# A change to a kernel

A Trainium2 kernel in Tile. Each change is traced through the code before it is run; then its result is given, and at the end why.

## The inputs

From the reference program:

~~~python
D_MODEL = 1024
BATCH = 1
SEQ = 512
DEPTH = 2
CTX_LEN = 256
GRID_W = 64
EPS = 1e-6
NEG_INF = -1e30
GLA_HEADS = 6
GLA_DK = 32
GLA_DV = 64
GLA_LOWRANK = 16
GLA_TAU = 16.0
GLA_CHUNK = 16
ROPE_BASE = 10000.0
SC_WIDTH = 256
SC_GROUPS = 4
NA_HEADS = 6
NA_DH = 64
NA_WIN_ROWS = 8
NA_WIN_COLS = 16
FFN_DIM = 2816
GLA_QK = GLA_HEADS * GLA_DK
GLA_V = GLA_HEADS * GLA_DV
NA_W = NA_HEADS * NA_DH
MIX_WIDTH = GLA_V + SC_WIDTH + NA_W
IN_SPLIT = (GLA_QK, GLA_QK, GLA_V, GLA_LOWRANK, GLA_LOWRANK, GLA_V,
            SC_WIDTH, SC_WIDTH, SC_WIDTH, NA_W, NA_W, NA_W)
IN_WIDTH = 2 * GLA_QK + 2 * GLA_V + 2 * GLA_LOWRANK + 3 * SC_WIDTH + 3 * NA_W
DEPTH_2 = 1
HEAD_DIM = 64
Q_BLOCK = 128
A_HEADS = 4
A_PATTERNS = ((128, 1), (512, 4), (2048, 16))
A_GROUPS = 3
A_WIDTH = A_HEADS * HEAD_DIM
B_HEADS = 4
B_WIDTH = B_HEADS * HEAD_DIM
IDX_HEADS = 4
IDX_DIM = 64
TOPK_MAX = 256
C_HEADS = 4
C_WIDTH = C_HEADS * HEAD_DIM
C_LORA_W = 32
C_LORA_A = 32
C_LORA_G = 64
C_LORA_V = 16
def setup_inputs(seed=0):
    out = dict(first_inputs(seed))
    for name, value in second_inputs(seed + 1).items():
        if name != "x":
            out[name + "_2"] = value
    return out
def setup_inputs(seed=0):
    import zlib
    import numpy as np
    out = dict(_drawn_inputs(seed))
    spreads = {}
    factors = {'gla_bg_fw': 8.0,
     'gla_bg_bw': 8.0,
     'gla_norm_g': 2.813,
     'sc_conv_b': 3.597,
     'na_rpb': 51.031,
     'ffn_conv_b': 2.854}
    for name, (base, spread) in spreads.items():
        noise = np.random.default_rng([zlib.crc32(name.encode()), seed]).standard_normal(out[name].shape)
        drawn = base * np.exp(spread * noise) if base else spread * noise
        out[name] = jnp.asarray(drawn.astype(out[name].dtype))
    for name, factor in factors.items():
        out[name] = (out[name] * factor).astype(out[name].dtype)
    return out
~~~

## The kernel

This version passes the check below. Parts that the changes do not touch are left out, as marked.

~~~python
import math
from contextlib import ExitStack
import numpy as np
import concourse.bacc as bacc
import concourse.bass as bass
import concourse.tile as tile
from concourse import bass_utils
from concourse import mybir
class Weave:
    HOP = 0.12
    def __init__(s, limits):
        s.tasks, s.lim = [], dict(limits)
        s.use = {r: 0 for r in limits}
        s.free = {e: 0.0 for e in "PAVGD"}
# ... lines 15 to 90 left out
        s.time = max(s.free.values())
cP, cA, cV, cG, cD, cN = (lambda c, e=e: (e, c) for e in "PAVGDN")
FT = mybir.dt.float32
FR = mybir.dt.float32r
# ... lines 95 to 116 left out
class K:
    def __init__(self, tc, ap, st):
        self.tc, self.nc, self.ap, self.st = tc, tc.nc, ap, st
        self.tab, self.since = None, []
    def pool(self, name, bufs=1, psum=False):
        if psum:
            return self.st.enter_context(self.tc.tile_pool(name=name, bufs=bufs, space=PSUM))
        return self.st.enter_context(self.tc.tile_pool(name=name, bufs=bufs))
# ... lines 125 to 129 left out
        return self.bp.tile(list(shape), FT, tag="g2", name="g2", bufs=NG2)
    def hl(self, i):
        return tuple(Tokens(x[:, i], c[:, i]) for x, c in zip(self.x2, self.hc))
# ... lines 133 to 168 left out
        (eng_lo or nc.vector).tensor_tensor(lo, x, hi.bitcast(FT), op=OP.subtract)
# ... lines 170 to 203 left out
    tiles = lambda *qs: [4 * q + i for i in range(4) for q in qs]
# ... lines 205 to 229 left out
def split_raw(k, raw, pool, tags, bufs):
    nc = k.nc
    n = raw.shape[1]
    hi, lo = (pool.tile([128, WN if pool is k.wpool else n], FR, tag=t, name=t, bufs=bufs)[:, :n] for t in tags)
# ... lines 234 to 236 left out
    nc.vector.tensor_tensor(lo, raw, hi.bitcast(FT), op=OP.subtract)
# ... lines 238 to 246 left out
def ada_piece(k, l, j):
    nc = k.nc
    both = None
    for h in range(2):
        src = k.ap["w_ada"][j, h]
        yield "+", "b", 1
        raw = [k.b3()[:, :512] for _ in range(2)]
# ... lines 254 to 324 left out
def norm_stats(k, x, sl, rs, after):
    nc = k.nc
    N = sl.stop - sl.start
    acc = [k.b3()[:, :N] for _ in range(2)]
# ... lines 329 to 339 left out
        ps = k.ps("at", [128, NL])[:, :n]
# ... lines 341 to 378 left out
class Gla:
# ... lines 380 to 448 left out
    def states(g):
        k, nc, V = g.k, g.k.nc, g.V
        W = (256, 256, 128)
        st = [[k.b3() for _ in range((6 * W[i]) // NT)] for i in range(3)]
# ... lines 453 to 577 left out
            tp = k.ps("at", [128, n, 128])
# ... lines 579 to 588 left out
        o = k.ps("at", [128, 128])
# ... lines 590 to 606 left out
        st = k.lpool.tile([128, 4, 2], FT, tag="nast", name="nast", bufs=4)
# ... lines 608 to 610 left out
            S[h] = k.ps("at", [128, 512])
# ... lines 612 to 640 left out
        S = k.ps("at", [128, 2, 256])
        for h in range(2):
            nc.tensor.matmul(S[:, h], qx[:, h], s.kk[p][:, CTX], start=True, stop=True)
        st = k.lpool.tile([128, 4, 2], FT, tag="nast", name="nast", bufs=4)
# ... lines 645 to 680 left out
        ps.append(k.ps("at", [128, NCX])[:M])
# ... lines 682 to 686 left out
        st, sp = i == 0, i == n - 1
# ... lines 688 to 695 left out
def dense_turns(k, src, kcs, xs, turns, M=128):
# ... lines 697 to 700 left out
    all_ = [p for t in turns for p in t[0]]
# ... lines 702 to 708 left out
        ps[1] = k.ps("at", [128, NCX])[:M]
    for j, (parts, waits, before, evac) in enumerate(turns):
# ... lines 711 to 721 left out
        if j == len(turns) - 1:
# ... lines 723 to 728 left out
def layer(k, w, l, x, xt, src):
# ... lines 730 to 791 left out
    def blk(j, ctx, evac, M=128):
        first = l == 0 and len(last) < 2
        if len(hn) > 1 and not last:
            turns = [([u], [t], None, evac if u[0] else None) for u, t in zip(full, hn)]
            t = w.add(dense_turns, k, k.ap["w_in_t"][l, j], range(8), h, turns, M, after=xt0[:7], bg=1)
# ... lines 797 to 801 left out
    g.Vt, a.Vt = ([k.b3() for _ in range(3)] for _ in range(2))
    om = [k.b3() for _ in range(8)]
# ... lines 804 to 893 left out
        tw.append(w.add(g.weights, c, after=gr + tc[n - 2:n - 1] * (n > 1), res=("g",)))
# ... lines 895 to 947 left out
    x = [k.b3() for _ in range(8)]
# ... lines 949 to 955 left out
    def closing(src, kcs, xs, q, waits, after, rate, first=None):
        done = [[None] * 8 for _ in units]
# ... lines 958 to 968 left out
        for m in range(8):
# ... lines 970 to 972 left out
            else:
                ev = plus(m, q, units[0])
                turns = [(units[0], [waits], None, marked(m, ev)), (units[1], (), last[7], plus(m, q, units[1]))]
                done[1][m] = w.add(lead, m, dense_turns(k, src(m), kcs, xs, turns), after=after(m), bg=1)
# ... lines 977 to 987 left out
    ys = [[None, None] for _ in range(22)]
# ... lines 989 to 997 left out
    def act(j):
# ... lines 999 to 1003 left out
        uh, ul = k.b3(FR), k.b3(FR)
# ... lines 1005 to 1010 left out
    for t, (j0, j1) in enumerate(((0, 8), (8, 15), (15, 22))):
        for j in range(j0, j1):
            pair = []
            for ab in range(2):
                dense_args = k, k.ap["ffn_up"][l, j, ab], range(8), h2
                if j == 0:
                    ev = [up(j, ab, u) for u in units] if upd else [None, up(j, ab)]
                    pair.append(w.add(dense_turns, *dense_args, [(u, [t], None, e) for u, t, e in zip(units, hn2, ev)], after=xw[:-1], bg=1))
                else:
                    pair.append(w.add(dense, *dense_args, upd, up(j, ab), 128, hn2, after=xw[:-1], bg=1))
                more(0.5)
            ut[j] = w.add(act, j, after=pair)
# ... lines 1023 to 1065 left out
def t2(k, shape=(128, 512), dt=FT):
    return k.b3p.tile(list(shape), dt, tag="t2", name="t2", bufs=k.NT2)
def t1(k, shape=(128, 256), dt=FT):
    return k.b2p.tile(list(shape), dt, tag="t1", name="t1", bufs=k.NT1)
def dense2(k, j, evac, halves=False):
# ... lines 1071 to 1074 left out
    for ts in (slice(0, 256), slice(256, 512)) if halves else (T4,):
        for kc in range(8):
            yield cP(0.32 if halves else 0.64)
            k.mm3([(ps[:, ts], ts)], tuple(t[:, kc:kc + 1] for t in w), [kc], k.x2, kc == 0, kc == 7)
# ... lines 1079 to 1081 left out
def values2(k, name, j, kcs, n, store):
    nc = k.nc
    xh, xl = k.x2
# ... lines 1085 to 1100 left out
class StageC:
# ... lines 1102 to 1126 left out
        ps = k.ps("at", [128, 512])
        nc.tensor.matmul(ps, k.c["lora"][:, i, p * 128:(p + 1) * 128], s.sm[6], start=True, stop=True)
        return ps
    def prepare(s, p):
# ... lines 1131 to 1162 left out
        ss = k.ps("at", [128, 512])
# ... lines 1164 to 1200 left out
        AX = [t2(k) for _ in range(4)]
# ... lines 1202 to 1222 left out
        bs = k.ps("at", [128, 512])
# ... lines 1224 to 1246 left out
        ps = k.ps("at", [128, 4, 128])
# ... lines 1248 to 1256 left out
        tp = k.ps("at", [128, 2, 128])
# ... lines 1258 to 1267 left out
            xp = k.ps("at", [128, 2, 128])
# ... lines 1269 to 1276 left out
            dp = k.ps("at", [128, 2, 2, 128])
# ... lines 1278 to 1296 left out
        tp = k.ps("at", [128, 4, 128])
# ... lines 1298 to 1308 left out
        ps = k.ps("at", [128, 4, 128])
# ... lines 1310 to 1316 left out
        mv = k.ps("at", [128, 2, 64])
# ... lines 1318 to 1330 left out
        ta = k.ps("at", [128, 2, 128])
# ... lines 1332 to 1339 left out
        ra = k.ps("at", [128, 4, 128])
# ... lines 1341 to 1371 left out
    def scan(s, p):
        k, nc, o = s.k, s.k.nc, s.o[p]
        St = [k.b2p.tile([128, 128], FT, tag="St", name="St", bufs=4) for _ in range(2)]
# ... lines 1375 to 1383 left out
                y = k.ps("at", [128, 2, 128])
# ... lines 1385 to 1407 left out
        mu = k.ps("at", [128, 512])
# ... lines 1409 to 1417 left out
        va = k.ps("at", [128, 512])
# ... lines 1419 to 1429 left out
def stage_vb(k):
    nc = k.nc
    k.vb = [t1(k) for _ in range(4)]
# ... lines 1433 to 1437 left out
class StageD:
    def __init__(s, k):
# ... lines 1440 to 1442 left out
        s.c = [{} for _ in range(4)]
# ... lines 1444 to 1467 left out
    def steps(s):
# ... lines 1469 to 1500 left out
        s.yo = [t2(k) for _ in range(2)]
# ... lines 1502 to 1623 left out
def padded(k, dst, n, order=False):
    nc = k.nc
    def evac(ps):
        dst[n] = [t2(k) for _ in range(2)]
# ... lines 1628 to 1644 left out
class StageA:
# ... lines 1646 to 1649 left out
    def values(s, g):
        k, nc = s.k, s.k.nc
        v = s.v[g] = [t1(k) for _ in range(4)]
# ... lines 1653 to 1659 left out
        s.v[g] = [t1(k) for _ in range(4)]
# ... lines 1661 to 1671 left out
        S1 = k.ps("at", [128, 2, 2, 128])
# ... lines 1673 to 1675 left out
            S0[h] = k.ps("at", [128, 512])
# ... lines 1677 to 1679 left out
        st = k.b2p.tile([128, 8, 2], FT, tag="st", name="st", bufs=6)
# ... lines 1681 to 1706 left out
        tp1 = k.ps("at", [128, 4, 128])
# ... lines 1708 to 1710 left out
            tp = k.ps("at", [128, 4, 128])
# ... lines 1712 to 1734 left out
class StageB:
# ... lines 1736 to 1739 left out
    def index(s, i):
# ... lines 1741 to 1763 left out
        for _ in range(16):
# ... lines 1765 to 1780 left out
        st = k.b2p.tile([128, 8, 2], FT, tag="st", name="st", bufs=6)
# ... lines 1782 to 1817 left out
class Merge:
# ... lines 1819 to 1828 left out
    def split(s):
        k = s.k
        s.x = [], []
        for i in range(2):
            h, l = t2(k, dt=FR), t2(k, dt=FR)
# ... lines 1834 to 1878 left out
class OutProj:
    def __init__(s, k, acc, x2d):
# ... lines 1881 to 1883 left out
        k.x1 = [[None] * 2 for _ in range(4)]
        s.st = [None] * 4
    def split(s, m):
        k, nc = s.k, s.k.nc
        h, l = (t[:, m] for t in k.x2)
# ... lines 1889 to 1892 left out
    def weights(s, h, q):
        k, nc = s.k, s.k.nc
        raw, = yield from load_raw(k, [k.ap["w2_out"][h, q]], 1024)
        for a in range(2):
            r = raw[:, a * 512:(a + 1) * 512]
            hi, lo = t2(k, dt=FR), t2(k, dt=FR)
# ... lines 1899 to 1909 left out
    def product(s, t, h):
        k, nc = s.k, s.k.nc
        mh, ml = k.x2
        ts = slice(t * 128, (t + 1) * 128)
        yield "+", "at", 1
        ps = k.ps("at", [128, 512])
# ... lines 1916 to 1931 left out
        st = s.st[t]
# ... lines 1933 to 1949 left out
            tp = k.ps("at", [128, 2, 128])
# ... lines 1951 to 1964 left out
    def add(s, w, parts, after):
        k, nc = s.k, s.k.nc
        def ln():
            yield cN(3.0)
            s.g, s.b = ([t1(k) for _ in range(4)] for _ in range(2))
# ... lines 1970 to 2009 left out
    V.tensor_tensor(le, bc(io[:, None, 128:160], 4, 32), bc(gs[:, :, None], 4, 32), op=OP.not_equal)
    V.scalar_tensor_tensor(le, le, -1e30, lg[:, :, 4:36], op0=OP.mult, op1=OP.add)
    m8 = R("m8r", 4, 8)
    ix = R("ix", 4, 8, dt=mybir.dt.uint32)
    for t in range(4):
        V.max(m8[:, t], le[:, t])
    for t in range(4):
        V.max_index(ix[:, t], m8[:, t], le[:, t])
    e = R("ex", 4, 2)
    V.tensor_copy(e, ix[:, :, 0:2])
    oh, one = R("oh", 4, 2, 32), R("oh2", 4, 32)
    V.tensor_tensor(oh, bc(io[:, None, None, 0:32], 4, 2, 32), bc(e[:, :, :, None], 4, 2, 32), op=OP.is_equal)
    V.tensor_tensor(one, oh[:, :, 0], oh[:, :, 1], op=OP.add)
    rp = k.ps("at", [128, 5, 32])
    flat = lambda x: x.rearrange("p a b -> p (a b)")
    nc.tensor.matmul(flat(rp[:, 0:4]), k.c["trist"], flat(one), start=True, stop=False)
    V.tensor_copy(pre[:, 1], one[:, 0])
    for t in range(1, 4):
        V.tensor_tensor(pre[:, t + 1], pre[:, t], one[:, t], op=OP.add)
    nc.tensor.matmul(flat(rp[:, 0:4]), k.c["ones"], flat(pre[:, 0:4]), start=False, stop=True)
    nc.tensor.matmul(rp[:, 4], k.c["ones"], pre[:, 4], start=True, stop=True)
    nx, suf = R("nx", 32), R("suf", 32)
    tmp, tm2, rj, xj, q, blk = R("tmp", 4, 2, 32), R("tm2", 4, 2, 32), R("rj", 4, 2), R("xj", 4, 2), R("q", 4, 2), R("blk", 4, 2)
    V.tensor_tensor(tmp, oh, bc(rp[:, 0:4, None, :], 4, 2, 32), op=OP.mult)
    V.tensor_reduce(rj, tmp, axis=AX.X, op=OP.add)
    V.tensor_scalar(q, rj, 1.0 / 64, -31.5 / 64, op0=OP.mult, op1=OP.add)
    V.tensor_scalar(q, q, MAGIC, -MAGIC, op0=OP.add, op1=OP.add)
    V.scalar_tensor_tensor(rj, q, -64.0, rj, op0=OP.mult, op1=OP.add)
    k.row = R("row", 4, 2)
    V.tensor_scalar(k.row, rj, 1.0, None, op0=OP.add)
    k.blk0, k.blk = R("blk0", 4, 2), blk
    V.scalar_tensor_tensor(k.blk0, q, 64.0, e, op0=OP.mult, op1=OP.add)
    ei = R("ei", 49)
    yield
    k.order(k.rows_made, V.tensor_scalar(nx, rp[:, 4], 1.0 / 64, -32.5 / 64, op0=OP.mult, op1=OP.add).ins)
    V.tensor_scalar(nx, nx, -0.25, MAGIC, op0=OP.max, op1=OP.add)
    V.tensor_scalar(nx, nx, -MAGIC, None, op0=OP.add)
    f = R("f", 4)
    V.tensor_reduce(f[:, 0:1], nx[:, EARLY:32], axis=AX.X, op=OP.max)
    V.scalar_tensor_tensor(nx[:, SWAP:SWAP + 1], f[:, 0:1], 0.0, nx[:, SWAP:SWAP + 1], op0=OP.is_equal, op1=OP.add)
    V.tensor_tensor_scan(suf[:, ::-1], k.c["ones"][:, 0:32], nx[:, ::-1], 0.0, op0=OP.mult, op1=OP.add)
    for i in (0, 8):
        cm = R("cm", 8, 32)
        V.tensor_tensor(cm, bc(suf[:, None, :], 8, 32), bc(io[:, i:i + 8, None], 8, 32), op=OP.is_gt)
        V.tensor_reduce(ei[:, i:i + 8], cm, axis=AX.X, op=OP.add)
    V.tensor_scalar(ei[:, 0:16], ei[:, 0:16], 1.0, 0.0, op0=OP.subtract, op1=OP.max)
    V.tensor_scalar(ei[:, 16:17], suf[:, 0:1], 1.0, None, op0=OP.subtract)
    V.tensor_scalar(f[:, 1:2], ei[:, 0:1], float(SWAP), None, op0=OP.subtract)
    V.tensor_scalar(f[:, 2:3], f[:, 1:2], -1.0, None, op0=OP.mult)
    V.tensor_scalar(ei[:, 17:49], io[:, 0:32], ei[:, 0:1], f[:, 2:3], op0=OP.is_equal, op1=OP.mult)
    V.tensor_tensor(ei[:, 17:49], ei[:, 17:49], io[:, 0:32], op=OP.add)
    V.tensor_copy(ei[:, 17 + SWAP:18 + SWAP], ei[:, 0:1])
    k.eid = R("eid", 49, dt=I32)
    V.tensor_copy(k.eid, ei)
    V.tensor_tensor(nx, suf, nx, op=OP.subtract)
    V.tensor_tensor(tm2, oh, bc(nx[:, None, None, :], 4, 2, 32), op=OP.mult)
    V.tensor_reduce(xj, tm2, axis=AX.X, op=OP.add)
    pl, p2 = R("pl", 4, 2), R("p2", 4, 2)
    V.tensor_scalar(pl, e, ei[:, 0:1], f[:, 2:3], op0=OP.is_equal, op1=OP.mult)
    V.tensor_scalar(p2, e, float(SWAP), f[:, 1:2], op0=OP.is_equal, op1=OP.mult)
    V.tensor_tensor(pl, pl, p2, op=OP.add)
    V.tensor_tensor(pl, pl, e, op=OP.add)
    V.tensor_tensor(xj, xj, q, op=OP.add)
    V.scalar_tensor_tensor(xj, xj, 31.0, pl, op0=OP.add, op1=OP.subtract)
    V.scalar_tensor_tensor(blk, q, 0.0, xj, op0=OP.is_gt, op1=OP.mult)
    V.tensor_tensor(blk, blk, pl, op=OP.add)
    sl = R("sl", 4, 2)
    V.scalar_tensor_tensor(sl, blk, 64.0, rj, op0=OP.mult, op1=OP.add)
    k.slot = R("slot", 4, 2, dt=I32)
    V.tensor_copy(k.slot, sl)
    gate, d = R("gate", 4, 2), R("dd", 4, 2)
    k.gate = gate
    V.tensor_reduce(gm, gt, axis=AX.X, op=OP.add)
    V.reciprocal(gm, gm)
    V.tensor_tensor(d[:, :, 0:1], m8[:, :, 1:2], m8[:, :, 0:1], op=OP.subtract)
    k.act(d[:, :, 0:1], d[:, :, 0:1], AF.Exp)
    V.tensor_scalar(d[:, :, 1:2], d[:, :, 0:1], 1.0, None, op0=OP.add)
    V.reciprocal(d[:, :, 1:2], d[:, :, 1:2])
    V.tensor_tensor(gate[:, :, 0:1], d[:, :, 1:2], gm[:, :, None], op=OP.mult)
    V.tensor_tensor(gate[:, :, 1:2], gate[:, :, 0:1], d[:, :, 0:1], op=OP.mult)
# ... lines 2090 to 2099 stand in the diff
        w = big(k)
        load = lambda w=w, j=j: k.nc.sync.dma_start(w, src(j, slice(0, 2048)))
        for c in range(4):
            out[4 * j + c] = w[:, c * 512:c * 512 + 512]
        loads.append(load) if j in late else load()
    return loads
PARTS = (0, 2, 1, 3, 4, 5)
def rows(k, blks, blk):
    nc, n = k.nc, len(blks)
    z = k.c2.tile([128, 3, 8], FT, tag="z", name="z", bufs=2)
    oh = [t1(k, [128, 4 // n, n, 64]) for _ in range(n)]
    for i, b in enumerate(blks):
        nc.vector.scalar_tensor_tensor(z[:, 0], blk.rearrange("p a b -> p (a b)"), b, k.row.rearrange("p a b -> p (a b)"), op0=OP.is_equal, op1=OP.mult)
        zz = z[:, 1 + i, 0:4]
        nc.vector.tensor_tensor(zz, z[:, 0, 0::2], z[:, 0, 1::2], op=OP.add)
        for j, o in enumerate(oh):
            m = 4 // n
            k.rows_made = nc.vector.tensor_tensor(o[:, :, i], k.c["iotas"][:, None, 1:65].to_broadcast([128, m, 64]),
                                                  zz[:, j * m:j * m + m, None].to_broadcast([128, m, 64]), op=OP.is_equal).ins
    out = []
    def part(i, after=None):
        h, i0 = i // 2, i % 2 * 2
        ps = k.ps("gl", [128, 2, 64 * n])
        for c in range(2):
            cs = slice((i0 + c) * 128, (i0 + c + 1) * 128)
            for t in range(4):
                mm = nc.tensor.matmul(ps[:, c], k.x1[t][h][:, cs], oh[t * n // 4][:, t % (4 // n)].rearrange("p a b -> p (a b)"),
                                      start=(t == 0), stop=(t == 3)).ins
                if after and c + t == 0:
                    k.order(after, mm)
        out.append(t1(k, [128, 2, 64 * n]))
        (nc.vector.tensor_copy if i % 2 else nc.scalar.copy)(out[-1], ps)
    return out, [lambda *a, i=i: part(i, *a) for i in range(4)]
# ... lines 2133 to 2140 stand in the diff
            k.x1[t][i] = k.gtp.tile([128, 512], FR, tag="gt", name="gt", bufs=9)
            nc.vector.tensor_tensor(k.x1[t][i], x, h[:, i].bitcast(FT), op=OP.subtract)
        k.x1h.append(h)
def join_rows(k):
    for t in range(4):
        for i in range(2):
            x = k.x1[t][i]
            k.x1[t][i] = k.gtp.tile([128, 512], FT, tag="gt", name="gt", bufs=9)
            k.nc.vector.tensor_tensor(k.x1[t][i], x.bitcast(FT), k.x1h[t][:, i].bitcast(FT), op=OP.add)
def rows4(k, blks, blk):
    nc = k.nc
    z = k.c2.tile([128, 8], FT, tag="z4", name="z4", bufs=2)
    zz = k.c2.tile([128, 4, 4], FT, tag="zz", name="zz", bufs=2)
    for i, b in enumerate(blks):
        nc.vector.scalar_tensor_tensor(z, blk.rearrange("p a b -> p (a b)"), b, k.row.rearrange("p a b -> p (a b)"), op0=OP.is_equal, op1=OP.mult)
        nc.vector.tensor_tensor(zz[:, :, i], z[:, 0::2], z[:, 1::2], op=OP.add)
    oh = []
    for t in range(4):
        o = t1(k, [128, 4, 64], FR)
        nc.vector.tensor_tensor(o, k.c["iotas"][:, None, 1:65].to_broadcast([128, 4, 64]), zz[:, t, :, None].to_broadcast([128, 4, 64]), op=OP.is_equal)
        oh.append(o.rearrange("p a b -> p (a b)"))
    out = []
    def part(i, after=None):
        if i % 2 == 0:
            k.gps = k.ps("gl", [128, 2, 256])
        cs = slice(i % 4 * 128, i % 4 * 128 + 128)
        for t in range(4):
            for j, x in enumerate((k.x1h[t][:, i // 4], k.x1[t][i // 4])):
                mm = nc.tensor.matmul(k.gps[:, i % 2], x[:, cs], oh[t], start=(t + j == 0), stop=(t + j == 4)).ins
                if after and t + j == 0:
                    k.order(after, mm)
        if i % 2:
            for a, copy in ((0, nc.scalar.copy), (1, nc.vector.tensor_copy)):
                out.append(t1(k))
                copy(out[-1], k.gps[:, a])
    return out, [lambda *a, i=i: part(i, *a) for i in range(8)]
def expert_block(k, x, W, ydst, queue, fill=()):
    nc = k.nc
    gu = k.ps("mm", [128, 512])
    for kc in range(8):
        nc.tensor.matmul(gu[0:64], x(kc), W(kc), start=(kc == 0), stop=(kc == 7))
        last = nc.tensor.matmul(gu[64:128], x(kc), W(8 + kc), start=(kc == 0), stop=(kc == 7)).ins
    GU = k.ep.tile([128, 512], FT, tag="GU", name="GU", bufs=2)
    k.act(GU[0:64], gu[0:64], AF.Silu)
    nc.vector.tensor_copy(GU[64:128], gu[64:128])
    n = (len(fill) + 1) // 2
    for f in fill[:n]:
        f(last)
    ht = k.ps("at", [128, 4, 128])
    for i in range(4):
        last = nc.tensor.transpose(ht[:, i], GU[:, i * 128:(i + 1) * 128], k.c["ident"]).ins
    HT = k.ep.tile([128, 4, 64], FT, tag="HT", name="HT", bufs=2)
    nc.scalar.copy(HT, ht[:, :, 0:64])
    nc.vector.tensor_tensor(HT, HT, ht[:, :, 64:128], op=OP.mult)
    for f in fill[n:]:
        f(last)
    yd = k.ps("mc", [128, 512])
# ... lines 2198 to 2204 stand in the diff
def experts(k, W, routing):
    nc = k.nc
    order = list(range(SWAP + 1)) + [32] + list(range(SWAP + 1, 32))
    xs = {}
    def gather(i, blk):
        bs = order[i:i + (4 if 4 <= i < 32 else 2)]
        t, parts = (rows4 if len(bs) == 4 else rows)(k, bs, blk)
        for a in range(len(bs)):
            if len(bs) == 4:
                xs[i + a] = lambda kc, a=a: t[kc][:, a * 64:a * 64 + 64]
            else:
                xs[i + a] = lambda kc, a=a: t[kc // 2][:, kc % 2, a * 64:a * 64 + 64]
        return parts
    def load(p):
        W.append([None] * 24)
        if p < EARLY:
            load_parts(k, W[p], PARTS, lambda j, c: k.ap["w_exp"][p, j][:, c])
            return
        e = nc.values_load(k.eid[0:1, 17 + p:18 + p], engines=(mybir.EngineType.SP,), min_val=0, max_val=31)
        load_parts(k, W[p], PARTS, lambda j, c: k.ap["w_exp"][bass.ds(e, 1), j].rearrange("a p n -> (a p) n")[:, c])
    for f in gather(0, k.blk0):
        f()
    drain(routing)
    for i, b in enumerate(order):
        p = b if b < 32 else SWAP
        if 0 < p < 30 and b < 32:
            load(p + 2)
        if b == 31:
            n = nc.values_load(k.eid[0:1, 16:17], min_val=0, max_val=15)
        if b == 30:
            t = big(k)
            ln2 = [[t[:, (2 * a + h) * 512:(2 * a + h + 1) * 512] for h in range(2)] for a in range(2)]
            for a in range(2):
                nc.sync.dma_start(t[:, a * 1024:(a + 1) * 1024], k.ap["ln2"][a])
        if i == 0:
            fill = gather(2, k.blk)
            fills = [fill[:2], fill[2:]]
        elif i == 2:
            split_rows(k)
            fill = gather(4, k.blk)
            fills = [fill[:4], fill[4:]]
        elif i % 4 == 0 and i < 32:
            if i == 28:
                join_rows(k)
            fill = gather(i + 4, k.blk)
            n = len(fill) // 4
            fills = [fill[a * n:a * n + n] for a in range(4)]
        elif i == 32:
            fills = [[]]
        expert_block(k, xs.pop(i), W[p].__getitem__, k.yd[b * 64:(b + 1) * 64], nc.scalar if i > 30 else nc.gpsimd, fills.pop(0))
        if order[i + 1:i + 2] != [32]:
            W[p] = None
        if i == 0:
            load_parts(k, W[2], PARTS[k.NEW2 - 6:], lambda j, c: k.ap["w_exp"][2, j][:, c])
            gates(k)
    beyond(k, n)
    return ln2
def beyond(k, n):
    tc, nc = k.tc, k.nc
    with tc.For_i(0, n, 1) as i:
        ec = k.ep.tile([1, 1], I32, tag="ec", name="ec", bufs=1)
        nc.vector.tensor_copy(ec, k.eid[0:1, bass.ds(i + 1, 1)])
        bc = k.ep.tile([128, 1], FT, tag="bc", name="bc", bufs=1)
        nc.vector.tensor_copy(bc, k.c["iotas"][:, bass.ds(i + 33, 1)])
        e = nc.values_load(ec, min_val=0, max_val=31)
# ... lines 2270 to 2276 stand in the diff
        for f in parts:
            f()
# ... lines 2279 to 2284 stand in the diff
        d = k.diag[t]
        for j in range(2):
            nc.gpsimd.tensor_scalar(d[:, j], k.c["ident"], k.gate[:, t, j:j + 1], None, op0=OP.mult)
def finish(k, ln2, out):
    nc = k.nc
    g, b = ln2
    halves = [slice(0, 512), slice(512, 1024)]
    ps = [[k.ps(n, [128, 512]) for n in ns] for ns in (("mm", "mm"), ("gl", "gl"), ("at", "at"), ("at", "mc"))]
    for t in range(4):
        for h in range(2):
            nc.tensor.matmul(ps[t][h], k.adiag, k.x1[t][h], start=True, stop=False)
    ys = []
    for t in range(4):
        y = big(k)
        ys.append((y[:, 0:1024], y[:, 1024:2048]))
        for j in range(2):
            nc.gpsimd.indirect_dma_start(out=ys[t][j], out_offset=None, in_=k.yd,
                                         in_offset=bass.IndirectOffsetOnAxis(ap=k.slot[:, t, j:j + 1], axis=0))
    for t in range(4):
        st = k.c2.tile([128, 16], FT, tag="lst", name="lst", bufs=4)
        for h, hs in enumerate(halves):
            for j in range(2):
                nc.tensor.matmul(ps[t][h], k.diag[t][:, j], ys[t][j][:, hs], start=False, stop=(j == 1))
            nc.vector.bn_stats(st[:, h * 6:h * 6 + 6], ps[t][h])
        nc.vector.bn_aggr(st[:, 12:14], st[:, 0:12])
        k.act(st[:, 14:15], st[:, 13:14], AF.Ln, bias=k.c["e5"])
        k.act(st[:, 14:15], st[:, 14:15], AF.Exp, scale=-0.5)
        for h, hs in enumerate(halves):
            x = k.x1[t][h]
            nc.vector.scalar_tensor_tensor(x, ps[t][h], st[:, 12:13], g[h], op0=OP.subtract, op1=OP.mult)
            if t == 3 and h == 0:
                nc.vector.scalar_tensor_tensor(x, x, st[:, 14:15], b[h], op0=OP.mult, op1=OP.add)
            else:
                nc.scalar.activation(x, x, AF.Identity, scale=st[:, 14:15])
                (nc.vector if t == 3 else nc.gpsimd).tensor_tensor(x, x, b[h], op=OP.add)
            nc.sync.dma_start(out[t * 128:(t + 1) * 128, hs], x)
def second(k, acc):
    nc = k.nc
    w = Weave({"w": NRAW, "s": NSPL, "mm": 2, "u": 2, "a": 1, "b": 1, "mc": 1, "at": 3, "gl": 2, "d": 1, "ix": 3, "pr": 1})
    od, oc = [None] * 2, [None] * 2
    oa, ob = ([t2(k) for _ in range(2)] for _ in range(2))
    C, D, B, A_ = StageC(k), StageD(k), StageB(k), StageA(k)
    ME = {n: Merge(k, n, o, acc, n == 3) for n, o in ((3, od), (2, oc), (1, ob), (0, oa))}
    users = []
    def dn(j, evac, after=()):
        users.append(w.add(dense2, k, j, evac, len(users) < 2, after=after, bg=1))
        return users[-1]
    cj = {j: dn(b, C.mix(j)) for j, b in ((6, C_L), (2, C_K), (0, C_R), (4, C_V), (3, C_K + 1), (1, C_R + 1), (5, C_V + 1))}
    dx = [dn(D_X + i, D.conv(i)) for i in (2, 3, 0, 1)]
    vb = w.add(stage_vb, k, bg=1)
    bi = [dn(B_IQ + p, padded(k, B.qx, p)) for p in range(2)] + [dn(B_IK, plain(k, B.ik, 0))]
    dz = [dn(D_Z + p, D.gate(p)) for p in range(2)]
    g3 = [dn(GATE + 24 + m, ME[3].gate(m)) for m in range(8)]
    prep, tails = [], [[], []]
    for p in range(2):
        pr = w.add(C.prepare, p, after=[cj[j] for j in (6, p, 2 + p, 4 + p)] + tails[0][1:2], res=("pr",))
        prep.append(pr)
        for c in range(4):
            u = [w.add(C.main, p, c, after=[pr], res=("u",))]
            u.append(w.add(C.side, p, c, after=[pr]))
            tails[p].append(w.add(C.tail, p, c, after=u))
            if len(tails[0] + tails[1]) > 2:
                for x in u:
                    x["after"].append((tails[0] + tails[1])[-3])
    scan = [w.add(C.scan, p, after=tails[p]) for p in range(2)]
    fc = [w.add(C.finish, p, oc, after=[scan[p]]) for p in range(2)]
    st = w.add(D.steps, after=[vb] + dx)
    dec = [w.add(D.decay, h, after=[st], res=("d",)) for h in range(4)]
    prev = []
    for c in range(4):
        lo = w.add(D.local, c, after=[st], res=("d",))
        prev = [w.add(D.state, c, after=[lo] + dec + prev)]
    fd = [w.add(D.finish, p, od, after=prev + dz) for p in range(2)]
    def merge(n, o, g, tail=()):
        M = ME[n]
        sp = w.add(M.split, after=o)
        ws = [None, None]
        parts = []
        for m in range(8):
            if m % 4 == 0:
                ws[m // 4] = w.add(M.weights, m // 4, after=o + list(tail[m + 3:m + 4]))
            parts.append(w.add(M.part, m, after=[sp, ws[m // 4], g[m]] + list(tail[m:m + 1])))
        return parts
    m3 = merge(3, fd, g3)
    ix = [w.add(B.index, i, after=bi + [vb], res=("ix",), bg=2) for i in (3, 2, 1)][::-1]
    bq = [[dn(B_Q + p, padded(k, B.q, p)), dn(B_K + p, plain(k, B.kk, p))] for p in range(2)]
    g2 = [dn(GATE + 16 + m, ME[2].gate(m), after=[m3[m]]) for m in range(8)]
    m2 = merge(2, fc, g2, m3)
    va = [w.add(A_.values, g, bg=1, after=fc) for g in range(3)]
    ab = [w.add(B.attend, p, i, ob, after=bq[p] + ([ix[i - 1]] if i else []) + [vb], res=("b",)) for p in range(2) for i in range(4)]
    pa = [[], []]
    def proj(p, after):
        for g in range(3):
            j = A_QK + p * 6 + g * 2
            pa[p] += [dn(j, padded(k, A_.q, (p, g), True), after), dn(j + 1, plain(k, A_.kk, (p, g), g > 0), after)]
    proj(0, fc)
    aa = [w.add(A_.attend, 0, r, oa, after=pa[0] + va, res=("a",)) for r in range(4)]
    g1 = [dn(GATE + 8 + m, ME[1].gate(m), after=[m2[m]]) for m in range(8)]
    m1 = merge(1, ab, g1, m2)
    proj(1, ab)
    aa += [w.add(A_.attend, 1, r, oa, after=pa[1] + va, res=("a",)) for r in range(4)]
    g0 = [dn(GATE + m, ME[0].gate(m), after=[m1[m]]) for m in range(8)]
    m0 = merge(0, aa, g0, m1)
    OutProj(k, acc, k.x2d).add(w, m0, users + [vb] + va + aa)
    w.add(clear_beyond, k, after=fd)
    w.run()
def final_norm(k, w, x, xt):
    nc = k.nc
    g = k.lpool.tile([128, 8], FT, tag="fng", name="fng")
    nc.gpsimd.dma_start(g, k.ap["final_norm_g"])
    rs = k.b3()
    def tile_(i, sl):
        n, j0 = sl.stop - sl.start, sl.start // 128
        t = k.b2()[:, :n]
        yield cV(0.1 + n * 0.0014)
        nc.vector.scalar_tensor_tensor(t, x[i][:, sl], g[:, i:i + 1], rs[:, sl], op0=OP.mult, op1=OP.mult)
        yield cA(0.15 + n * 0.0008)
        hi = k.x2[0][:, i, sl]
        nc.scalar.copy(hi, t)
        yield cV(0.1 + n * 0.0012)
        nc.vector.tensor_tensor(k.x2[1][:, i, sl], t, hi.bitcast(FT), op=OP.subtract)
        yield cP(0.11 * n / 128)
        tp = k.ps("at", [128, n // 128, 128])
        for j in range(n // 128):
            nc.tensor.transpose(tp[:, j], t[:, j * 128:(j + 1) * 128], k.c["ident"])
        o = k.b2([128, n // 128, 128])
        yield cA(0.15 + n * 0.0008)
        nc.scalar.copy(o, tp)
        yield cN(0.1)
        nc.scalar.dma_start(k.x2d[:, j0:j0 + n // 128, i * 128:(i + 1) * 128], o)
    for sl, ts in zip((slice(0, 256), slice(256, 512)), xt):
        st = w.add(norm_stats, k, x, sl, rs, ts)
        for i in range(8):
            w.add(tile_, i, sl, after=[st])
def body(tc, ap):
    nc = tc.nc
    with ExitStack() as st:
        k = K(tc, ap, st)
        k.dp = st.enter_context(tc.tile_pool(name="dr", bufs=1, space=bass.MemoryType.DRAM))
        k.xd = k.dp.tile([8, 128, NT], FT, name="xd", tag="xd")
        k.x2d = k.dp.tile([128, 4, 1024], FT, name="x2d", tag="x2d")
        k.csd = k.dp.tile([2, 128, 1024], FT, name="csd", tag="csd")
        k.vd = k.dp.tile([2, 512, 256], FT, name="vd", tag="vd")
        k.yd = k.dp.tile([NB * 64, 1024], FT, name="yd", tag="yd")
        k.pp = k.pool("pm", psum=True)
        k.gpool = k.pool("g")
        consts(k)
        right = lambda st, name: st.enter_context(tc.tile_pool(name=name, bufs=1, side="right"))
        sw = ExitStack()
        sb = ExitStack()
# ... lines 2435 to 2441 stand in the diff
                o, k.st = k.st, s1
                k.cpool, k.lpool = k.pool("c"), k.pool("l")
                k.bp = k.pool("b")
                k.st = o
                ada_prep(k)
                x = [k.b3() for _ in range(8)]
                w = Weave({"w": NRAW, "b": 4, "s": NSPL, "mm": 2, "at": 1, "g": 1, "o": 1})
                def start(i, t):
                    yield cD(1.1)
                    nc.sync.dma_start(t, ap["xT"][i])
                    yield cN(2.2)
                xt = [[w.add(start, i, x[i]) for i in range(8)]]
                k.gla_load = gla_consts(k)
                k.half, k.turn = 0, {"done": True, "end": 0.0}
                k.mcx = k.ps("mc", [128, 2, NCX])
                k.adat = {}
                k.junk = k.cs.rearrange("p a b -> p (a b)").bitcast(mybir.dt.bfloat16)
                for l in range(2):
                    x, xt = layer(k, w, l, x, xt, None if l else ap["xT"])
                final_norm(k, w, x, xt)
                w.run()
                s0.close()
                k.wpool = right(sw, "w2")
        k.c2, k.gtp = k.pool("c2"), k.pool("gt")
# ... lines 2466 to 2481 stand in the diff
        routing = router(k)
        next(routing)
        finish(k, experts(k, W, routing), ap["out"])
def f32(a):
    return np.ascontiguousarray(a, dtype=np.float32)
def hostprep(I):
    o={}; f=f32
    o['c2']=f(np.stack([I['c'][0].reshape(8,128).T, I['c_ctx'].reshape(8,128).T],-1))
    o['b_ada']=f(I['b_ada'].reshape(2,48,128).transpose(0,2,1))
    wa=I['w_ada']
    o['w_ada']=f(wa[0,:,:2048].reshape(2,4,128,8,256).transpose(3,0,2,1,4).reshape(8,2,128,1024))
    o['w_adaH']=f(wa.reshape(2,2,512,24,2,128).transpose(0,3,1,5,4,2).reshape(2,24,2,128,1024))
    o['w_adaF']=f(wa[1].reshape(1024,48,128).transpose(1,2,0))
    cb=np.stack([I['c'][0],I['c_ctx']]).reshape(2,2,512).transpose(1,0,2).reshape(2,1,1024)
    o['cb']=f(np.broadcast_to(cb,(2,128,1024)))
    for n in('norm_mix_g','norm_ffn_g'): o[n]=f(I[n].reshape(2,8,128).transpose(0,2,1))
    o['xT']=f(np.concatenate([I['x'][0],I['ctx'][0]],0).T.reshape(8,128,768))
    w=I['w_in']
    def blkT(w):
        K,M=w.shape[-2:]; l=w.shape[:-2]
        v=w.reshape(l+(K//128,128,M//128,128)); n=len(l)
        return f(v.transpose(tuple(range(n))+(n+2,n+1,n,n+3)).reshape(l+(M//128,128,K)))
    z=np.zeros((2,1024,96),np.float32)
    cols=[w[:,:,768:800],z, w[:,:,192:320], w[:,:,0:128], w[:,:,320:384], w[:,:,128:192], w[:,:,2336:2720], w[:,:,1952:2336], w[:,:,800:1184], w[:,:,1440:1696], w[:,:,1696:1952], w[:,:,1184:1440]]
    o['w_in_t']=blkT(np.concatenate(cols,-1))
    wv=np.concatenate([w[:,:,384:768],w[:,:,2720:3104]],-1)
    o['w_in_v']=f(wv.reshape(2,2,4,128,3,256).transpose(0,4,1,3,2,5).reshape(2,3,2,128,1024))
    wg=np.zeros((2,32,384),np.float32)
    wf,wb=I['gla_wg2_fw'],I['gla_wg2_bw']
    wg[:,0:16,0:128]=wf[:,:,0:128]; wg[:,16:32,128:256]=wb[:,:,0:128]; wg[:,0:16,256:320]=wf[:,:,128:]; wg[:,16:32,320:384]=wb[:,:,128:]
    o['gla_wg2']=wg
    bf,bb=I['gla_bg_fw'],I['gla_bg_bw']
    o['gla_bg']=f(np.stack([bf[:,:128],bb[:,:128],np.concatenate([bf[:,128:],bb[:,128:]],-1)],-1))
    ng=I['gla_norm_g']; o['gla_norm_g']=f(np.concatenate([ng,ng],-1)[:,:,None])
    o['sc_w']=f(np.concatenate([I['sc_conv_w'],I['sc_conv_b'][:,None]],1).reshape(2,4,2,128).transpose(0,3,2,1))
    o['w_out']=blkT(I['w_out'])
    up=blkT(I['ffn_w_up']); o['ffn_up']=f(up.reshape(2,2,22,128,1024).transpose(0,2,1,3,4))
    o['ffn_cw']=f(np.concatenate([I['ffn_conv_w'],I['ffn_conv_b'][:,None]],1).reshape(2,4,44,128).transpose(0,3,2,1))
    dn=I['ffn_w_down'].reshape(2,22,128,8,128)
    D=np.zeros((2,3,8,128,1024),np.float32)
    for t,(a,b) in enumerate(((0,8),(8,15),(15,22))): D[:,t,:,:,:(b-a)*128]=dn[:,a:b].transpose(0,3,2,1,4).reshape(2,8,128,-1)
    o['ffn_dn']=D
    t=np.arange(512); nf=8
    inv=(np.float32(10000.0)**(-np.arange(nf,dtype=np.float32)/np.float32(nf))).astype(np.float32)
    ang=np.concatenate([(t//64).astype(np.float32)[:,None]*inv,(t%64).astype(np.float32)[:,None]*inv],-1).astype(np.float32)
    fi=(np.arange(128)%32)//2
    o['cos']=f(np.cos(ang)[:,fi].T); o['sin']=f(np.sin(ang)[:,fi].T)
    R=np.zeros((128,128),np.float32); i=np.arange(0,128,2); R[i+1,i]=-1; R[i,i+1]=1
    o['rotT']=R
    j,ii=np.meshgrid(np.arange(128),np.arange(128),indexing='ij')
    o['m_f']=f((j<ii)*1.0+(j==ii)*2.0); o['m_u']=(j>ii).astype(np.int32)
    p=np.arange(128)
    o['hm4']=f((p[:,None]//32)==np.arange(4)); o['hm2']=f((p[:,None]//64)==np.arange(2))
    o['bd4']=f((p[:,None]//32)==(np.arange(256)//64)); o['bd2']=f(((p[:,None]//32)%2)==(np.arange(128)//64))
    rpb=I['na_rpb']; c=np.arange(64); cs=np.clip(c-8,0,48)
    tab=np.zeros((2,3,128,6,256),np.float32)
    for pat,b in enumerate((0,1,3)):
        w0=min(max(16*b-8,0),32)
        r=np.arange(8)[:,None,None,None]; cc=(16*b+np.arange(16))[None,:,None,None]; r2=np.arange(8)[None,None,:,None]; c2=(w0+np.arange(32))[None,None,None,:]
        dr=np.broadcast_to(r2-r+7,(8,16,8,32)).reshape(128,256); dc=np.broadcast_to(np.clip(c2-cc+15,0,30),(8,16,8,32)).reshape(128,256)
        ok=np.broadcast_to((c2>=cs[cc])&(c2<cs[cc]+16),(8,16,8,32)).reshape(128,256)
        tab[:,pat]=np.where(ok[None,:,None],rpb[:,:,dr,dc].transpose(0,2,1,3),np.float32(-1e30))
    o['na_bias']=f(tab.reshape(2,3,128,3,2,256).transpose(0,1,3,2,4,5))
    o['final_norm_g']=f(I['final_norm_g'].reshape(8,128).T)
    return o
OFF={}
o=0
for n,s in (('a_qkv',2304),('b_qkv',768),('b_idx_q',256),('b_idx_k',64),('b_idx_w',4),('c_in',896),('d_z',256),('d_xbc',512),('d_dt',4),('gates',4096)):
    OFF[n]=o; o+=s
def hostprep2(I):
    o={}; f=f32
    w=I['w_in_2'][0]
    sl=lambda n,a,b: w[:,OFF[n]+a:OFF[n]+b]
    cols=[sl('c_in',0,896),sl('d_z',0,256),sl('d_xbc',0,512),sl('b_idx_q',0,256),sl('b_idx_k',0,64),sl('b_idx_k',0,64),sl('b_qkv',0,512)]
    aq=sl('a_qkv',0,2304).reshape(1024,3,3,2,128)
    cols.append(aq[:,0:2].transpose(0,3,2,1,4).reshape(1024,12*128))
    cols.append(sl('gates',0,4096))
    W=np.concatenate(cols,1); MB=W.shape[1]//128
    assert MB==64,MB
    o['w2_t']=f(W.reshape(8,128,MB,128).transpose(2,1,0,3).reshape(MB,128,1024))
# ... lines 2562 to 2614 left out
    I = {n: np.asarray(a) for n, a in inputs.items()}
# ... lines 2616 to 2629 left out
~~~

## The check

Each version is built for the chip and then run in the instruction-level simulator with its race detector on. The run must end, and the outputs must be finite and agree with the reference within bounds. A version can fail by a data race, a semaphore race, a deadlock, NaN or inf, wrong values, a read of memory that it has not written, or a refusal by the build. The simulator fills memory that was never written with NaN and refuses most reads of bytes that still belong to an earlier tile. Tile gives a tile its slot at its first write; tiles of one tag take their slots in the order in which the code first writes them, while other ready work may be reordered; a deadlock over slots is found when the kernel is built. The race detector takes semaphore waits and drains, with what follows from them, as order. Queue order serves between TensorE's matmuls and transposes, except in the row-tile case below; on another engine it does not order a compute instruction's write after an earlier compute instruction's read, whatever the distance. It also counts as data races, when nothing orders them, two engines on one PSUM bank and 32-partition quadrant, reads included; two matmuls from different row tiles of one tiling mode into one bank and quadrant; and two Pool instructions in which different Q7 cores both read or both write the same 16 partitions, the cores being counted from each operand's start partition. A wait on an engine's compute instruction covers its earlier compute instructions. Most reads of SBUF or PSUM bytes last written under another tensor's name are refused, padding included.

## Change 1, to the kernel above

~~~diff
--- before.py
+++ after.py
@@ -2090,10 +2090,13 @@
 def big(k):
     k.turns = (k.turns + 1) % (k.NEW + k.NEW2)
     if k.turns < k.NEW - 1:
-        return k.ep.tile([128, 2048], FT, tag="ew", name="ew", bufs=k.NEW - 1)
+        return k.epr.tile([128, 2048], FT, tag="ew", name="ew", bufs=k.NEW - 1)
+    if k.turns == k.NEW + k.NEW2 - 2:
+        k.pair = k.hp.tile([128, 2, 2048], FT, tag="x2l", name="ewp")
+        return k.pair[:, 0]
     if k.turns == k.NEW + k.NEW2 - 1:
-        return k.ep.tile([128, 2048], FT, tag="ewb", name="ewb")
-    return k.ep2.tile([128, 2048], FT, tag="ew2", name="ew2", bufs=k.NEW2)
+        return k.pair[:, 1]
+    return k.ep2.tile([128, 2048], FT, tag="ew2", name="ew2", bufs=k.NEW2 - 1)
 def load_parts(k, out, js, src, late=()):
     loads = []
     for j in js:
@@ -2133,8 +2136,9 @@
 def split_rows(k):
     nc = k.nc
     k.x1h = []
+    x1h = k.hp.tile([128, 4, 2, 512], FR, tag="x2h", name="x1h")
     for t in range(4):
-        h = k.ep.tile([128, 2, 512], FR, tag="x1h", name="x1h", bufs=4)
+        h = x1h[:, t]
         for i in range(2):
             x = k.x1[t][i]
             nc.scalar.copy(h[:, i], x)
@@ -2198,7 +2202,7 @@
     for kc in range(4):
         nc.tensor.matmul(yd[0:64], HT[:, kc], W(16 + 2 * kc), start=(kc == 0), stop=(kc == 3))
         nc.tensor.matmul(yd[64:128], HT[:, kc], W(17 + 2 * kc), start=(kc == 0), stop=(kc == 3))
-    Y = k.ep.tile([128, 512], FT, tag="Y", name="Y", bufs=2)
+    Y = k.ep.tile([128, 512], FT, tag="Y", name="Y")
     nc.scalar.copy(Y, yd)
     for h in range(2):
         queue.dma_start(ydst[:, h * 512:(h + 1) * 512], Y[h * 64:(h + 1) * 64])
@@ -2270,7 +2274,7 @@
         w = [None] * 6
         def weights(n):
             if w[n // 4] is None:
-                w[n // 4] = k.ep.tile([128, 2048], FT, tag="ew", name="ew", bufs=k.NEW - 1)
+                w[n // 4] = k.epr.tile([128, 2048], FT, tag="ew", name="ew", bufs=k.NEW - 1)
                 nc.sync.dma_start(w[n // 4], k.ap["w_exp"][bass.ds(e, 1), n // 4].rearrange("a p n -> (a p) n"))
             return w[n // 4][:, n % 4 * 512:n % 4 * 512 + 512]
         t, parts = rows(k, [bc], k.blk)
@@ -2279,6 +2283,7 @@
         expert_block(k, lambda kc: t[kc // 2][:, kc % 2], weights, k.yd[bass.ds(i * 64 + 2112, 64)], nc.scalar)
 def gates(k):
     nc = k.nc
+    k.diag = [k.ep.tile([128, 2, 128], FT, tag="dg", name="dg", bufs=4) for _ in range(4)]
     k.adiag = k.ep.tile([128, 128], FT, tag="ad", name="ad")
     nc.gpsimd.tensor_scalar(k.adiag, k.c["ident"], ALPHA, None, op0=OP.mult)
     for t in range(4):
@@ -2435,7 +2440,7 @@
         with ExitStack() as s1:
             if True:
                 s0 = ExitStack()
-                k.hp = right(sw, "h")
+                k.hp = right(st, "h")
                 k.x2 = tuple(k.hp.tile([128, 8, 512], FR, tag=n, name=n) for n in ("x2h", "x2l"))
                 k.wpool, hc = right(s0, "w"), right(s0, "hc")
                 k.hc = tuple(hc.tile([128, 8, NCX], FR, tag=n, name=n) for n in ("hch", "hcl"))
@@ -2466,16 +2471,15 @@
         k.b2p = k.pool("b2")
         k.c3, k.b3p = (sb.enter_context(tc.tile_pool(name=n, bufs=1)) for n in ("c3", "b3"))
         k.brp = right(sw, "br")
-        k.NT2, k.NT1, k.NEW, k.NEW2, k.turns = 34, 20, 6, 9, -1
+        k.NT2, k.NT1, k.NEW, k.NEW2, k.turns = 34, 20, 6, 10, -1
         consts2(k)
         acc = [t2(k) for _ in range(8)]
         second(k, acc)
         sw.close()
         sb.close()
-        k.ep, k.ep2 = right(st, "ep"), k.pool("ep2")
+        k.epr, k.ep2, k.ep = right(st, "epr"), k.pool("ep2"), k.pool("ep")
         W = [[None] * 24 for _ in range(3)]
         src = lambda p: lambda j, c: ap["w_exp"][p, j][:, c]
-        k.diag = [k.ep.tile([128, 2, 128], FT, tag="dg", name="dg", bufs=4) for _ in range(4)]
         load_parts(k, W[0], PARTS, src(0))
         load_parts(k, W[1], PARTS, src(1))
         load_parts(k, W[2], PARTS[:k.NEW2 - 6], src(2))
~~~

### Trace

1. Hunks in order.
- `big`: "ew" moves to the new right pool `epr`; the last two turns come from one tile `ewp` [128,2,2048] under tag "x2l" in `hp`; "ewb" goes; "ew2" gets `NEW2 - 1` slots.
- `split_rows`: four "x1h" tiles become one [128,4,2,512] float32r tile under tag "x2h" in `hp`.
- `expert_block`: `Y` loses `bufs=2`.
- `beyond`: "ew" comes from `epr`.
- `gates`: `k.diag` is created here.
- `body`: `hp` moves from stack `sw` to `st`.
- `NEW2` goes from 9 to 10.
- Pools `epr` (right), `ep2` and `ep` (left) are opened; the old `k.diag` line goes.

2. Ring count. The cycle has `NEW + NEW2` = 16 turns. Turns 0 to 4 take "ew" (5 slots). Turns 5 to 13 take "ew2", 9 calls against `bufs` 9. Turn 14 makes `ewp` and returns half 0; turn 15 returns half 1. Previously turns 5 to 13 also made 9 "ew2" calls and turn 14 took "ewb". Capacity grows from 15 parts to 16, but parts 14 and 15 share one slot and are released together.

3. Call numbering, with n the running call of `big`. `W[0]` takes n 0 to 5, `W[1]` n 6 to 11, `W[2]` with `PARTS[:4]` n 12 to 15. After block i=0, `PARTS[4:]` = (4, 5) takes n 16, 17. `load(p + 2)` then gives `W[p]` n = 6p to 6p+5 up to `W[31]`, n 186 to 191. `ln2` is n 192, the `finish` tiles n 193 to 196. `PARTS[:4]` and `PARTS[4:]` together fill all 24 entries of `W[2]`.

4. Does a load wait on a slot whose reader is behind it? `load(p + 2)` is traced before block p. Call n reuses the slot of n−16. For `W[p+2]` that is n from 6p−4 to 6p+1: four parts of `W[p-1]`, already read, and two parts of `W[p]`, read by the block traced next. Before the change the distance was 15 and reached three parts of `W[p]`. Block p needs only `W[p]`, loaded earlier on the same queue, so the ordinary turns close.

5. The pair. A new `ewp` at n ≡ 14 (mod 16) needs both n−16 and n−15 released.
- n=30 is the first call of `W[5]`, traced before block 3; it needs n 14, 15 of `W[2]`, read in block 2.
- n=46 is call 4 of `W[7]`, before block 5; it needs n 30, 31, parts 0 and 2 of `W[5]`, read by the `gu` matmuls of block 5.
- n=62 is call 2 of `W[10]`; it needs n 46, 47 of `W[7]`, read in block 7.
- n=190 is call 4 of `W[31]`, before block p=29; it needs n 174, 175 of `W[29]`.

Since n ≡ 14 is even and 6 is even, both halves always lie in one expert. No wait reaches beyond `W[p]`, so no cycle forms.

6. The SWAP case. `order` puts b=32 after SWAP and reuses `W[SWAP]`; that step issues no load because of `b < 32`. `load(SWAP + 2)` may wait on parts of `W[SWAP]` until the extra block ends. That block reads `W[SWAP]`, already resident. Its sync queue carries nothing it needs, as `Y` stores go on `nc.gpsimd` or `nc.scalar`. One case remains: `load` for `p >= EARLY` reads `k.eid` on SP, which is written in `drain(routing)` before the loop. The reach here is shorter than before.

7. `beyond` takes up to six "ew" tiles against five slots inside `For_i`. `gu` requests `W(kc)` and `W(8 + kc)`, parts 0, 2, 1, 3, then `yd` parts 4, 5; part 5 reuses part 0 after `gu`. Which "ew" tiles are live across the loop? `ln2` is n 192, turn 0, an "ew" tile read in `finish`. Before the change 192 mod 15 = 12 gave "ew2". This differs and needs its own trace.

8. Live "ew" tiles at the loop. `W[30]` is n 180 to 185, turns 4 to 9; `W[31]` is n 186 to 191, turns 10 to 15. All are released once block b=31 ends. `ln2` is written at `if b == 30:` by `nc.sync.dma_start(t[:, a * 1024:(a + 1) * 1024], k.ap["ln2"][a])` into "ew", reusing n 176 of `W[29]`, and stays live until `finish` reads `g[h]`, `b[h]`. Four "ew" slots remain for the loop.

9. The loop with four slots. Trace order in `gu`: kc=0 loads part 0 and part 2; kc=4 loads part 1 (`W(4)`) and part 3 (`W(12)`). That is four tiles. Part 0 is last read at kc=3, part 2 likewise. `yd` kc=0 asks `W(16)`, `W(17)`, part 4; kc=2 asks `W(20)`, part 5. Parts 4 and 5 wait for parts 0 and 2, whose readers are the `gu` matmuls, which depend on nothing later. Tile assigns slots from the free pool, so four slots suffice and the body completes each trip.

10. `finish` takes n 193 to 196, turns 1 to 4, four "ew" tiles, while `ln2` holds the fifth. The total is exactly 5, and the loop's tiles are released by then. All four tiles get a slot.

11. Tag "x2l". `ewp` is 2·2048·4 = 16384 bytes per partition; `x2l` is 8·512·4 = 16384. Its first write, n=14, waits for release of `k.x2[1]`, read in `second` by `OutProj.product`. Router lines before 2010 are left out; whether they read `k.x2` cannot be seen. A reader there would not depend on the weight DMAs, and the old code closed `hp` at `sw.close()` before the router. Each half is written whole by `dma_start(w, src(j, slice(0, 2048)))` under the name `ewp` before `W(n)` reads it. A float32 to float32 copy needs no cast.

12. Tag "x2h". `x1h` is 4·2·512·4 = 16384 bytes, equal to the slot. `nc.scalar.copy(h[:, i], x)` writes each slice before the subtract, `rows4` and `join_rows` read it. It is allocated once.

13. `Y` with one slot. `ep` is opened through `k.pool("ep")`, default `bufs=1`. The next `nc.scalar.copy(Y, yd)` waits on both stores through the release. For i>30 the stores sit on the scalar queue ahead of that copy, which only serialises.

14. `k.diag`. `gates` runs after block 0, writes all eight `d[:, j]` on GpSimd with matching start partitions, and `finish` reads them. Four tiles, four slots.

15. Pool order and space. `hp` is the first right pool printed; `w2` and `br` above it close at `sw.close()`, then `epr` opens. Expert phase, right side: before, ew 40 + ewb 8 + x1h 16 + dg 4 + ad 0.5 + GU 4 + HT 2 + Y 4 + ec, bc, about 78.5 KiB. Now `hp` 32 + ew 40 = 72 right, and left `ep` dg 4 + ad 0.5 + GU 4 + HT 2 + Y 2 = 12.5, together 84.5 KiB. "ew2" stays 72 KiB. Growth is 6 KiB. Known items: ew2 72, these 84.5, gt 9·2 = 18, t1 20·1 = 20, giving 194.5 KiB against about 208. Pools `g`, `c2` and the rest of `b2` are left out, so the total cannot be formed; about 13.5 KiB remain for them.

16. Weighing. No race, unwritten read or slot cycle follows from the printed lines. The riskiest new access is `ln2` holding an "ew" slot across `For_i`, closed by the four-slot trace of step 9 and the exact count of five in step 10. The open risks are a space refusal from the 6 KiB growth and a slot deadlock at the loop, both possible and neither shown. The forecast is a pass.

Verdict before the run: it passes the check (chance of passing: 62 in 100).

### Result

The version deadlocked.

~~~text
DeadlockException: Deadlock detected!
Tile ew_23647 (needed by I-23567, BassTileLoopBlock from kernel.py::2268) is waiting for a slot of tag 'ew' (without tag= or offset=, a tile's tag is its name) of pool 'epr' (bufs=5); only 1 of that tag's slots is held (by ew_23457), but this control-flow block can't start until as many are free as its body uses.
If the tiles on a line above must be live at the same time, raise bufs= for their tag or give some of them another tag.
  line 2628, in kernel: with tile.TileContext(nc) as tc:
~~~

## Trying a fix

Loop block I-23567, from line 2268, is the `For_i` in `beyond`. It starts only when as many "ew" slots of `epr` are free as its body uses. The body creates six "ew" tiles over bufs=5, so it wants all five; ew_23457 holds one. The held tile is `ln2`: raising `NEW2` to 10 made the cycle 16 turns, and call 192 falls on turn 0, tag "ew". With 15 turns it fell on turn 12, "ew2". `ln2` is read only in `finish`, after the loop, so its slot never frees in time. Step 9's four-slot argument ignores this entry condition. One repair is to keep `ln2` out of "ew". Taking it from "ew2" restores its former tag at no space; a sixth "ew" slot would raise both the space and possibly the body's demand.

~~~diff
--- before.py
+++ after.py
@@ -2237,5 +2237,5 @@
             n = nc.values_load(k.eid[0:1, 16:17], min_val=0, max_val=15)
         if b == 30:
-            t = big(k)
+            t = k.ep2.tile([128, 2048], FT, tag="ew2", name="ew2", bufs=k.NEW2 - 1)
             ln2 = [[t[:, (2 * a + h) * 512:(2 * a + h + 1) * 512] for h in range(2)] for a in range(2)]
             for a in range(2):
~~~

The loop finds all five "ew" slots free once blocks 30 and 31 end. `ln2` takes the "ew2" slot of call 181, a part of `W[30]`, read by the block traced next; all `W[31]` loads stand earlier on the sync queue, so no cycle forms. The `finish` tiles become calls 192 to 195, turns 0 to 3, after the loop. No bytes are added. The unseen space total, with the change's 6 KiB growth, remains the main risk. Chance of passing: 83 in 100.

The patched version passed the check.

The run confirms that moving `ln2` off "ew" frees the loop, and the space total passed too; the patched version was not run on a chip. The patch cures the fault for the check and keeps every hunk of the change. The `ln2` load now waits for block 30 to read the part of call 181, where it had waited only for a part of `W[29]`. No other tile of `big` is live across `For_i`.

## Why change 1 failed

The deciding rule comes from the message: this control-flow block cannot start until as many "ew" slots are free as its body uses, whatever the order in which its readers would free them. Nothing in `big` states that requirement: before the change only the remainder 192 mod 15 = 12 kept all five "ew" slots free at the loop.

On a chip. The build stops while the instructions are being ordered, so no program exists and nothing reaches a chip.

The trace in hindsight. Step 8 found the deciding fact: "Four "ew" slots remain for the loop." Step 9 then dismissed it: "Tile assigns slots from the free pool, so four slots suffice and the body completes each trip." It assumed that a `For_i` body can start with fewer free slots than it uses, as in unrolled code. No printed line supports that this loop can start with four free. The count in `gu` is right as dataflow, but it does not show how a dynamic loop claims its slots.

The printed code showed the loss of margin: one allocation line in `weights`, reached for six parts, with five free slots before the change and four after. The slot deadlock should have stayed open as the leading risk; step 16 listed it only as "possible", and it wrongly called the held "ew" slot "closed by the four-slot trace of step 9 and the exact count of five in step 10". The count of step 10 concerns `finish`, which is reached only after the loop, so it says nothing about the loop's entry. The call numbers in steps 3, 5, 8 and 10 recount correctly.

To carry over. When a change alters the period of a round-robin allocator such as `big`, recompute the tag of every long-lived tile. For each tag that a `For_i` body allocates, check that the slots held across the loop leave as many free as the body uses, which is all of them when the body creates at least as many tiles as the tag has slots.
